# A change to a kernel

A Trainium2 kernel in raw Bass. Each change is traced through the code before it is run; then its result is given, and at the end why.

## The inputs

From the reference program:

~~~python
D_MODEL = 1024
BATCH = 1
SEQ = 256
DEPTH = 2
GRID_W = 64
CTX_LEN = 256
N_MIXERS = 2
N_GLA_LAYERS = (DEPTH + 1) // 2
N_MLA_LAYERS = DEPTH // 2
EPS = 1e-6
GLA_HEADS = 4
GLA_DK = D_MODEL // 2 // GLA_HEADS
GLA_DV = D_MODEL // GLA_HEADS
GLA_GATE_RANK = 16
GLA_GATE_NORMALIZER = 16.0
GLA_CHUNK = 64
GLA_IN = 2 * GLA_HEADS * GLA_DK + 2 * GLA_HEADS * GLA_DV
MLA_HEADS = 8
MLA_NOPE = 128
MLA_ROPE = 64
MLA_QK = MLA_NOPE + MLA_ROPE
MLA_V = 128
MLA_Q_RANK = 384
MLA_KV_RANK = 256
MLA_DOWN = MLA_Q_RANK + MLA_KV_RANK + MLA_ROPE
ROPE_THETA = 10000.0
ROPE_FREQS = MLA_ROPE // 4
Q_BLOCK = 128
D_FF = 2816
CONV_W = 3
DEPTH_2 = 1
HEAD_DIM = 64
ATTN_HEADS = 8
ATTN_W = ATTN_HEADS * HEAD_DIM
CONV_W_2 = 256
MEM_HEADS = 4
MEM_W = MEM_HEADS * HEAD_DIM
MIX_W = ATTN_W + CONV_W_2 + MEM_W
N_MEM = 256
DILATED_PATTERNS = ((128, 1), (512, 4), (2048, 16))
ROPE_THETA_2 = 500000.0
ROT_DIM = HEAD_DIM // 4
CONV_K = 31
FFN_CONV_K = 3
NORM_EPS = 1e-6
NEG_INF = -1e30
def setup_inputs(seed=0):
    out = dict(first_inputs(seed))
    for name, value in second_inputs(seed + 1).items():
        if name != "x":
            out[name + "_2"] = value
    return out
def setup_inputs(seed=0):
    import zlib
    import numpy as np
    out = dict(_drawn_inputs(seed))
    spreads = {}
    factors = {'gla_gate_b': 5.015,
     'gla_out_norm': 5.1,
     'mla_q_lora_norm': 8.0,
     'mla_kv_lora_norm': 8.0,
     'mla_q_norm': 8.0,
     'mla_k_norm': 8.0,
     'ffn_conv_b': 6.059,
     'mix_norm_g_2': 7.408,
     'mem_norm_g_2': 8.0,
     'q_norm_g_2': 8.0,
     'k_norm_g_2': 8.0,
     'mq_norm_g_2': 8.0,
     'mk_norm_g_2': 8.0,
     'conv_dw_b_2': 4.762,
     'conv_ln_g_2': 7.767,
     'conv_ln_b_2': 8.0,
     'ffn_norm_g_2': 3.95,
     'ffn_dw_b_2': 4.129}
    for name, (base, spread) in spreads.items():
        noise = np.random.default_rng([zlib.crc32(name.encode()), seed]).standard_normal(out[name].shape)
        drawn = base * np.exp(spread * noise) if base else spread * noise
        out[name] = __import__('jax').numpy.asarray(drawn.astype(out[name].dtype))
    for name, factor in factors.items():
        out[name] = (out[name] * factor).astype(out[name].dtype)
    return out
~~~

## The kernel

This version passes the check below. Parts that the changes do not touch are left out, as marked.

~~~python
from contextlib import ExitStack
import numpy as np
import concourse.bass as bass
from concourse import mybir
F32 = mybir.dt.float32
F32R = mybir.dt.float32r
I32 = mybir.dt.int32
U32 = mybir.dt.uint32
ACT = mybir.ActivationFunctionType
ALU = mybir.AluOpType
AX_X = mybir.AxisListType.X
P = 128
D = 1024
KD = D // P
T = 256
TT = 2 * T
EPS = 1e-6
RING = 4
RAWS = 8
LATE = 10
FF_T = 2816 // P
# ... lines 22 to 24 left out
GH, MH, AH, MEMH = 4, 8, 8, 4
# ... lines 26 to 57 left out
RAW_OF = []
# ... lines 59 to 89 left out
SUMMED = ["mix0", "ffn0", "mix1", "ffn1", "smix", "sffn"]
# ... lines 91 to 96 left out
NBANKS = {"mix0": ((6, 7), 7, (4, 5, 6)), "mix1": ((0, 1), 3, (4, 5, 6)), "smix": ((0,), 3, (4, 5, 6)),
          "ffn0": ((4, 5), 6, (3, 4, 5)), "ffn1": ((4, 5), 6, (3, 4, 5)), "sffn": ((7,), 6, None)}
HID_BANK = 6
# ... lines 100 to 116 left out
def build(nc, wstream, params, consts, x_in, ctx_in, mem_in, pos_in, w2_in, gla_c, mla_c, sec_c, out):
    with ExitStack() as ctx:
        def sem(name):
            return ctx.enter_context(nc.semaphore(name))
        S = {}
# ... lines 122 to 134 left out
        def sb(stack, name, shape, dt=F32):
            return stack.enter_context(nc.sbuf_tensor(name, shape, dt))
# ... lines 137 to 139 left out
        Hhi_ = sb(ctx, "Hhi_", [P, KD * TT + 128], F32R)
# ... lines 141 to 148 stand in the diff
        whi = sb(ctx, "whi", [P, RING, 1024], F32R)
# ... lines 150 to 154 left out
        amod = [sb(ctx, f"amod{L}", [P, 32]) for L in (0, 1)]
# ... lines 156 to 158 left out
        ps = ctx.enter_context(nc.psum_tensor("ps", [P, 8, 512], F32))
# ... lines 160 to 164 left out
            gv = sb(part, "gv", [P, 4, D])
            glac = sb(part, "glac", [P, 2 * P + TT])
            w2 = sb(part, "w2", [P, TT])
            z1 = sb(part, "z1", [P, TT])
            gcum = sb(part, "gcum", [P, 3, TT])
            gexp = sb(part, "gexp", [P, 3, TT])
# ... lines 171 to 181 left out
        with ExitStack() as part:
            sb(part, "gap_", [P, 80])
            of = sb(part, "of", [P, KD, TT])
            yhi = sb(part, "yhi", [P, KD, TT], F32R)
            ylo = sb(part, "ylo", [P, KD, TT], F32R)
# ... lines 187 to 194 stand in the diff
            Hf1 = sb(part, "Hf1", [P, KD, TT])
            mlac = sb(part, "mlac", [P, P + 2 * T])
# ... lines 197 to 206 stand in the diff
            gsc = sb(part, "gsc", [P, 2])
# ... lines 208 to 212 left out
        with ExitStack() as part:
            Pm = sb(part, "Pm", [P, 2, 2, TT])
            PTm = sb(part, "PTm", [P, 2, 4, T])
# ... lines 216 to 223 stand in the diff
            sqs = sb(part, "sqs", [P, 2, TT])
            rr = sb(part, "rr", [P, 2, TT])
            xg = sb(part, "xg", [P, 2, TT])
            svt = sb(part, "svt", [P, 2, TT])
# ... lines 228 to 232 left out
            Pb = sb(part, "Pb", [P, 3, 2, 2, T])
            PTb = sb(part, "PTb", [P, 2, 2, 2, T])
            bmx = sb(part, "bmx", [P, 3, 2, 2])
            bsum = sb(part, "bsum", [P, 3, 2, 2])
# ... lines 237 to 244 stand in the diff
        ones = con[:, CCOL["ones"]:CCOL["ones"] + P]
        blk64 = con[:, CCOL["blk64"]:CCOL["blk64"] + P]
        eps = con[:, CCOL["eps"]:CCOL["eps"] + 1]
        def pc(name, j=0, n=1):
            return par[:, PCOL[name] + j:PCOL[name] + j + n]
# ... lines 250 to 272 left out
        def lo_slot(pool, n, i=0):
            pool.wait_ge(S["hi_ready"], n + 1 + RAWS * i)
            r = RAW_OF[n] % RAWS
            nc.gpsimd.tensor_tensor(wlo[:, r, :], raw[:, r, :], whi[:, n % RING, :].bitcast(F32), ALU.subtract).then_inc(S["lo_ready"], 1)
        def slot_products(pe, n, i, hi_products, lo_products, signal=None):
            pe.wait_ge(S["hi_ready"], n + 1 + RAWS * i)
            for source, products in ((whi[:, n % RING], hi_products), (wlo[:, RAW_OF[n] % RAWS], lo_products)):
                if products is lo_products:
# ... lines 281 to 286 stand in the diff
        def tile_products(o, c0, k0, kn_, xhi, xlo, start, stop):
            his, los = [], []
            for k in range(kn_):
                c = c0 + k * P
                his.append((o, c, P, True, xhi(k0 + k), start and k == 0, False))
                his.append((o, c, P, True, xlo(k0 + k), False, False))
# ... lines 293 to 301 stand in the diff
        def first_tiles(pe, n, banks, xhi, xlo, ntok, norm):
            for s in range(len(banks)):
# ... lines 304 to 343 left out
        def norm_place(t, i, h):
            if t == "mix1":
                return ps[:, 4 + i % 2, 0:T]
            return ps[:, NBANKS[t][2][i % 3], h * T:(h + 1) * T]
        block = ctx.enter_context(nc.Block())
        counters = {"d": 0, "a": 0}
        def dlink(ins):
            counters["d"] += 1
            ins.then_inc(S["dve_step"], 1)
            nc.vector.wait_ge(S["dve_step"], counters["d"])
# ... lines 354 to 357 left out
        BATCHES = [(0, 0, 3), (0, 3, 4), (0, 4, 8), (0, 8, 12), (1, 0, 4), (1, 4, 8), (1, 8, 11), (1, 11, 12)]
# ... lines 359 to 400 left out
        def gain_scale(dve, L, n, batches, c0=0, c1=16):
# ... lines 402 to 412 left out
            nc.vector.tensor_tensor(cut(gain), x, cut(gain), ALU.add).then_inc(S["amod"], 1)
# ... lines 414 to 483 left out
        def totals(t):
            N = SUMMED.index(t)
# ... lines 486 to 519 left out
        def norm_act(act, t, src, ready, ntok, scale, shift, hi, lo):
# ... lines 521 to 526 left out
            for i, (k, halves) in enumerate(norm_items(t)):
                if t == "mix0" and k == 3:
                    mod_row(act, 1)
                if t == "mix1" and i == 11:
                    hi_slot(act, START["cq"] + RING)
                if t == "mix1" and 12 <= i < 15:
# ... lines 533 to 540 stand in the diff
                        ins = nc.scalar.activation(hi(k)[:, seg], x, ACT.Identity, bias=shift(k, h))
                ins.then_inc(S["n_hi"], 1)
        def norm_dve(dve, t, src, ready, ntok, scale, shift, hi, lo):
            N = NORMS.index(t)
# ... lines 545 to 548 left out
            def low(i):
# ... lines 550 to 557 stand in the diff
                        ins = nc.vector.scalar_tensor_tensor(lo(k)[:, seg], x, shift(k, h), hi(k)[:, seg].bitcast(F32),
                                                             ALU.add, ALU.subtract)
                ins.then_inc(S["n_lo"], 1)
            for i, (k, halves) in enumerate(items):
# ... lines 562 to 568 left out
                for h in halves:
                    seg = slice(h * T, (h + 1) * T)
                    ins = nc.vector.scalar_tensor_tensor(norm_place(t, i, h), src(k)[:, seg], scale(k, h),
                                                         ps[:, NBANKS[t][1], seg], ALU.mult, ALU.mult)
                ins.then_inc(S["n_xn"], 1)
# ... lines 574 to 579 stand in the diff
            firsts = 3 if ntok == TT else 2
# ... lines 581 to 597 left out
            for m in range(KD):
                pe.wait_ge(S[f"{t}_dn"], m + 1)
# ... lines 600 to 606 stand in the diff
                        pe.wait_ge(S[f"{t}_free"], 48)
# ... lines 608 to 611 left out
        def ffn_act(act, f, ntok):
# ... lines 613 to 615 left out
            def up_pair(q, i):
                act.wait_ge(S[f"{t}_pair"], i * 4 + q + 1)
                for j in (2 * q, 2 * q + 1):
# ... lines 619 to 622 left out
                    nc.scalar.activation(acc[:, j % 4, :], ps[:, j % 4, 0:ntok], ACT.Identity,
                                         scale=pdyn(f"cw{f}_1", i * 8 + j), bias=pdyn(f"cb{f}", i * 8 + j)).then_inc(S[f"{t}_u"], 1)
                    hi_slot(act, s0 + RING + j, i)
                act.wait_ge(S[f"{t}_free"], i * 8 + 4 + 2 * q + 2)
# ... lines 627 to 633 stand in the diff
# ... lines 634 to 651 left out
        def ffn_dve(dve, f, ntok, gate):
# ... lines 653 to 670 left out
            def product(q, i):
                dve.wait_ge(S[f"{t}_free"], i * 8 + 4 + 2 * q + 2)
                dve.wait_ge(S[f"{t}_s"], i * 4 + q + 1)
                hf = ps[:, HID_BANK, 0:ntok]
                nc.vector.tensor_tensor(hf, hf, uu[:, 2 * q % 4, :], ALU.mult).then_inc(S[f"{t}_hf"], 1)
# ... lines 676 to 683 stand in the diff
# ... lines 684 to 728 left out
        def mem_act(act, j):
# ... lines 730 to 737 left out
            if j == 4:
                for n, gain in enumerate((gsc2[:, 0:1], pc("g_sk"))):
                    nc.scalar.activation(gsw[:, n, :], secc[:, 0:P], ACT.Copy, scale=gain).then_inc(S["t_gsw"], 1)
# ... lines 741 to 744 left out
# ... lines 745 to 751 stand in the diff
# ... lines 752 to 758 left out
        def mem_rows(dve, ks):
            dve.wait_ge(S["e_rv"], 1)
            for k in ks:
                x = ps[:, 1 + k % 2, 0:T]
                if k >= 2:
# ... lines 764 to 770 stand in the diff
                y = ps[:, bank, (h * T if ntok == TT else 0):(h * T if ntok == TT else 0) + T]
# ... lines 772 to 777 left out
        def out_pe(pe, stage, xhi, xlo, ntok, signal, ready, step):
            s0 = START[stage]
            for m in range(KD):
                pe.wait_ge(signal, m + 1)
                if m == 0:
                    pe.wait_ge(S["hi_ready"], s0 + 1)
                    pe.wait_ge(S["lo_ready"], s0 + 1)
                    w, v = whi[:, s0 % RING], wlo[:, RAW_OF[s0] % RAWS]
                    for k in range(KD):
                        pe.wait_ge(ready, step * (k + 1))
                        c = slice(k * P, (k + 1) * P)
                        o = ps[:, 0, 0:ntok]
                        nc.tensor.matmul(o, w[:, c], xhi(k), start=k == 0, stop=False)
                        nc.tensor.matmul(o, w[:, c], xlo(k), start=False, stop=False)
                        mm = nc.tensor.matmul(o, v[:, c], xhi(k), start=False, stop=k == KD - 1)
                    mm.then_inc(S["slot_used"], 1)
                else:
                    column_tile(pe, s0 + m, m % 4, xhi, xlo, ntok)
        FOLLOWING = {"go": "ffn0", "mo": "ffn1", "so": "sffn"}
        def out_act(act, stage, ntok, signal):
            s0 = START[stage]
            nc.scalar.preload_act_table_set(LN_EXP)
            def after_residual(m):
                square(act, FOLLOWING[stage], m, ntok, signal)
# ... lines 802 to 808 stand in the diff
# ... lines 809 to 813 left out
        def out_dve(dve, stage, ntok, gate, signal, banks=(0, 1, 2, 3)):
            s0 = START[stage]
            def after_square(m):
# ... lines 817 to 823 stand in the diff
# ... lines 824 to 833 left out
        SC_BANK = (5, 3)
# ... lines 835 to 849 left out
        def gla_pe(pe):
            xhi, xlo = H(0, TT)
            n = START["gate"]
            first_tiles(pe, n, (n % 4, (n + 1) % 4), xhi, xlo, TT, "mix0")
# ... lines 854 to 872 left out
            for c in range(2):
# ... lines 874 to 876 left out
                for kp in range(4):
                    n = START["gv"] + 4 * c + kp
                    if c == 0 and kp == 0:
                        pe.wait_ge(S["hi_ready"], n + 1)
                        pe.wait_ge(S["lo_ready"], n + 1)
                        for tt in range(4):
                            pe.wait_ge(S["g_abs"], 5 + tt)
# ... lines 884 to 893 stand in the diff
                    for k2 in range(2):
# ... lines 895 to 901 stand in the diff
                    slot_products(pe, n, 0, his, los)
            pe.wait_ge(S["gvc"], 4)
            mod_products(pe, 0, 4)
            pe.wait_ge(S["gvc"], 8)
# ... lines 906 to 972 left out
            for m in range(8):
# ... lines 974 to 976 left out
                if m >= 3:
                    pe.wait_ge(S["g_y"], m - 2)
# ... lines 979 to 981 left out
# ... lines 982 to 1000 stand in the diff
                nc.scalar.activation(l, ps[:, 4 + m % 4, :], ACT.Abs, bias=pc("gate_b", m)).then_inc(S["g_abs"], 1)
# ... lines 1002 to 1065 left out
            for m in range(8):
                n = START["gr"] + m
                act.wait_ge(S["slot_used"], used(n))
# ... lines 1069 to 1075 stand in the diff
            out_act(act, "go", TT, S["go_x"])
        def gla_dve(dve):
# ... lines 1078 to 1124 left out
            def states(c):
# ... lines 1126 to 1130 left out
                for j in range(NB - 1):
# ... lines 1132 to 1136 left out
                    ins.then_inc(S["g_S"], 1)
                    dve.wait_ge(S["g_S"], (NB - 1) * c + j + 1)
            first(0)
            second(0)
# ... lines 1141 to 1147 stand in the diff
                    first(2)
# ... lines 1149 to 1161 left out
            for m in range(8):
# ... lines 1163 to 1171 stand in the diff
        MLA_NORM = [(0, 3, 7, 384, T), (3, 2, 6, 256, TT), (5, 1, 5, 64, TT)]
        UP = [(START["uq"] + j, None) for j in range(6)] + [(START[w] + j, half) for w in ("uk", "uv") for j in range(2) for half in range(2)]
        def mla_dst(m):
            name, j, ntok = MLA_SRC[m]
            return kpe[:, :] if name == "kpe" else (ckv if name == "ckv" else cq)[:, j, :]
# ... lines 1177 to 1187 left out
        def mla_pe(pe):
# ... lines 1189 to 1217 left out
            for s, (n, half) in enumerate(UP):
# ... lines 1219 to 1224 left out
                elif s == 6:
                    pe.wait_ge(S["m_clo"], 5)
                if s >= 2:
                    pe.wait_ge(S["m_ev"], s - 1)
                his, los = [], []
                if s < 10:
# ... lines 1231 to 1244 stand in the diff
                slot_products(pe, n, 0, his, los, signal=S["m_half"] if half == 0 else None)
# ... lines 1246 to 1284 left out
            def turns(p, qt):
                for e in range(2):
                    pe.wait_ge(S["a_pn"], 4 * p + 2 * qt + e + 1)
# ... lines 1288 to 1294 stand in the diff
                if h >= 2:
                    pe.wait_ge(S["a_oh"], 2 * (h - 1))
# ... lines 1297 to 1300 left out
            def out_part(tile, h0, h1):
                pe.wait_ge(S["hi_ready"], mo + tile + 1)
                pe.wait_ge(S["lo_ready"], mo + tile + 1)
# ... lines 1304 to 1312 stand in the diff
            mod_products(pe, 1, 8)
            mod_products(pe, 1, 9)
            pe.wait_ge(S["m_rot"], 2)
            pe.wait_ge(S["m_ev"], 14)
# ... lines 1317 to 1339 left out
        def mla_act(act):
# ... lines 1341 to 1359 left out
            for s, (n, half) in enumerate(UP):
                up_done(act, s)
                b = 2 * (s % 2)
                if s < 6:
# ... lines 1364 to 1366 left out
                    act.wait_ge(S["m_ev"], s + 1)
                    nc.scalar.activation(Hf1[:, s, :], mq[:, 2 * s:2 * s + 2, :], ACT.Square).then_inc(S["m_qsq"], 1)
                elif s < 10:
# ... lines 1370 to 1376 stand in the diff
                    down_std(2)
# ... lines 1378 to 1422 left out
        def mla_dve(dve):
            mod_bias(dve, 5)
            dlink(nc.vector.tensor_scalar(gsc[:, :], par[:, PCOL["g_qn"]:PCOL["g_qn"] + 2], 192.0 ** -0.5, None, ALU.mult))
            for g, (m0, cnt, bank, n, ntok) in enumerate(MLA_NORM):
# ... lines 1427 to 1429 left out
                for m in range(m0, m0 + cnt):
                    name, j, _n = MLA_SRC[m]
                    gain = {"ckv": pc("g_kvl", j), "kpe": pc("g_kr"), "cq": pc("g_ql", j)}[name]
                    nc.vector.scalar_tensor_tensor(mla_dst(m), mla_dst(m), gain, mrst[:, g, 0:ntok], ALU.mult, ALU.mult).then_inc(S["m_cn"], 1)
# ... lines 1434 to 1442 stand in the diff
                                               ALU.mult, ALU.mult).then_inc(S["m_qn"], 1)
            def key_squares(i):
                dve.wait_ge(S["m_ev"], 7 + i)
# ... lines 1446 to 1479 left out
            def rows(p, qt):
# ... lines 1481 to 1484 left out
                for e in range(2):
                    x = Pm[:, e, qt, :]
# ... lines 1487 to 1495 stand in the diff
            rows(0, 0)
# ... lines 1497 to 1511 left out
        NORMED = ["mk", "qm", "q01", "k01", "q23", "k23"]
# ... lines 1513 to 1516 left out
        TURN = (0, 5)
        SO_BANKS = (2, 3, 1, 4, 2, 3, 5, 4)
        def mixed(n):
# ... lines 1520 to 1526 stand in the diff
                    sums(between)
# ... lines 1528 to 1547 left out
            for kq in range(2):
                his, los = [], []
                for k4 in range(4):
# ... lines 1551 to 1557 stand in the diff
                slot_products(pe, START["mv"] + kq, 0, his, los)
# ... lines 1559 to 1592 left out
            for kp in range(4):
                his, los = [], []
                for k2 in range(2):
# ... lines 1596 to 1602 stand in the diff
                slot_products(pe, START["sv"] + kp, 0, his, los)
# ... lines 1604 to 1611 left out
            def out_part(tiles, n0, n1, final=False):
# ... lines 1613 to 1615 left out
                for n in range(n0, n1):
# ... lines 1617 to 1619 left out
                    else:
                        pe.wait_ge(S["s_ch"], 1)
                        ks = (4, 5)
                    for k in ks:
# ... lines 1624 to 1632 stand in the diff
            pe.wait_ge(S["s_ev"], 4)
# ... lines 1634 to 1682 left out
        def turns(pe, n):
            for e in range(2):
# ... lines 1685 to 1687 left out
# ... lines 1688 to 1694 stand in the diff
# ... lines 1695 to 1705 left out
        def sec_act(act):
# ... lines 1707 to 1732 left out
            def turned(n):
                for e in range(2):
# ... lines 1735 to 1737 left out
                    nc.scalar.activation(PTb[:, n % 2, e, :, :].rearrange("p k (q t) -> p q k t", t=P),
# ... lines 1739 to 1745 stand in the diff
            squares("mk")
            next_hi(START["mv"])
            act.wait_ge(S["slot_used"], used(START["mv"] + 1))
# ... lines 1749 to 1776 left out
# ... lines 1777 to 1783 stand in the diff
# ... lines 1784 to 1788 left out
            def conv_silu():
                act.wait_ge(S["s_cn"], 1)
                for j in range(2):
# ... lines 1792 to 1798 stand in the diff
# ... lines 1799 to 1838 left out
        def sec_dve(dve):
# ... lines 1840 to 1850 left out
            def two(ap):
                return ap.rearrange("p (a t) -> p a t", t=T)
# ... lines 1853 to 1883 left out
            def recips(n):
# ... lines 1885 to 1887 left out
# ... lines 1888 to 1894 stand in the diff
# ... lines 1895 to 1932 left out
# ... lines 1933 to 1939 stand in the diff
        def ada_col(L, part_):
            return lambda k, h: ada[L][:, 16 * part_ + 2 * k + h:16 * part_ + 2 * k + h + 1]
# ... lines 1942 to 1954 stand in the diff
                "smix": (half, [], T, g("g_smix"), None, *dsts[T]),
# ... lines 1956 to 2119 left out
def _pad(a, width=1024):
# ... lines 2121 to 2141 left out
    half = FF_T * P
# ... lines 2143 to 2199 left out
    half = FF_T * P
# ... lines 2201 to 2267 left out
~~~

## The check

Each version is built for the chip and then run in the instruction-level simulator with its race detector on. The run must end, and the outputs must be finite and agree with the reference within bounds. A version can fail by a data race, a semaphore race, a deadlock, NaN or inf, wrong values, a read of memory that it has not written, or a refusal by the build. The simulator fills memory that was never written with NaN and refuses most reads of bytes that still belong to an earlier tile. The race detector takes semaphore waits and drains, with what follows from them, as order. Queue order serves between TensorE's matmuls and transposes, except in the row-tile case below; on another engine it does not order a compute instruction's write after an earlier compute instruction's read, whatever the distance. It also counts as data races, when nothing orders them, two engines on one PSUM bank and 32-partition quadrant, reads included; two matmuls from different row tiles of one tiling mode into one bank and quadrant; and two Pool instructions in which different Q7 cores both read or both write the same 16 partitions, the cores being counted from each operand's start partition. A wait on an engine's compute instruction covers its earlier compute instructions. Most reads of SBUF or PSUM bytes last written under another tensor's name are refused, padding included.

## Change 1, to the kernel above

~~~diff
--- before.py
+++ after.py
@@ -141,8 +141,24 @@
         with ExitStack() as same:
             Haside_lo = sb(same, "Haside_lo", [P, MOD_UNIT, 1024])
         Hlo_ = sb(ctx, "Hlo_", [P, KD * TT + 128], F32R)
-        Hhi, Hlo = (x[:, 0:KD * TT].rearrange("p (k t) -> p k t", t=TT) for x in (Hhi_, Hlo_))
-        Nhi, Nlo = (x[:, 48:48 + KD * TT].rearrange("p (k t) -> p k t", t=TT) for x in (Hhi_, Hlo_))
+        def woven(x):
+            return x.rearrange("p (k a i) -> p k i a", a=2, i=T)
+        def woven_pairs(x):
+            rows = x[:, :, :].rearrange("p k t -> p (k t)").rearrange("p (m a s i) -> p m s i a", a=2, s=2, i=P)
+            return lambda k, odd=None: rows[:, k // 2, k % 2] if odd is None else rows[:, k, odd]
+        def in_turn(x):
+            return x.rearrange("p (i a) -> p i a", a=2)
+        def in_two_turns(x):
+            return x.rearrange("p (i b a) -> p i b a", b=2, a=2)
+        def two_turns(x):
+            return x.rearrange("p (b a i) -> p i b a", b=2, a=2)
+        def in_order(x):
+            return x.rearrange("p (a i) -> p a i", a=2)
+        def out_of_turn(x):
+            return x.rearrange("p (i a) -> p a i", a=2)
+        Hhi, Hlo = (woven(x[:, 0:KD * TT]) for x in (Hhi_, Hlo_))
+        Fhi, Flo = (x[:, 0:KD * TT].rearrange("p (k t) -> p k t", t=TT) for x in (Hhi_, Hlo_))
+        Nhi, Nlo = (woven(x[:, 48:48 + KD * TT]) for x in (Hhi_, Hlo_))
         with ExitStack() as same:
             raw = sb(same, "raw", [P, RAWS, 1024])
         wlo = sb(ctx, "wlo", [P, RAWS, 1024], F32R)
@@ -187,8 +203,8 @@
             sb(part, "glac_", [P, 2 * P + TT])
         with ExitStack() as part:
             sb(part, "gap_f", [P, 80])
-            hidhi = sb(part, "hidhi", [P, FF_T, TT], F32R)
-            hidlo = sb(part, "hidlo", [P, FF_T, TT], F32R)
+            hidhi = woven(sb(part, "hidhi", [P, FF_T * TT], F32R)[:, :])
+            hidlo = woven(sb(part, "hidlo", [P, FF_T * TT], F32R)[:, :])
             u = sb(part, "u", [P, 4, TT])
             cs = sb(part, "cs", [P, KD, 38])
         with ExitStack() as part:
@@ -197,10 +213,10 @@
             cq = sb(part, "cq", [P, 3, T])
             ckv = sb(part, "ckv", [P, 2, TT])
             kpe = sb(part, "kpe", [P, TT])
-            cqhi = sb(part, "cqhi", [P, 3, T], F32R)
-            cqlo = sb(part, "cqlo", [P, 3, T], F32R)
-            ckvhi = sb(part, "ckvhi", [P, 2, TT], F32R)
-            ckvlo = sb(part, "ckvlo", [P, 2, TT], F32R)
+            cqsplit = woven_pairs(sb(part, "cqsplit", [P, 6, T], F32R))
+            cqhi, cqlo = cqsplit, lambda k: cqsplit(3 + k)
+            ckvhi = woven(sb(part, "ckvhi", [P, 2 * TT], F32R)[:, :])
+            ckvlo = woven(sb(part, "ckvlo", [P, 2 * TT], F32R)[:, :])
             mq = sb(part, "mq", [P, 12, T])
             kn = sb(part, "kn", [P, MH, TT])
             mv = sb(part, "mv", [P, 4, D])
@@ -216,8 +232,8 @@
         with ExitStack() as part:
             Paside = sb(part, "Paside", [P, MOD_UNIT, 1024])
         with ExitStack() as part:
-            hidhi1 = sb(part, "hidhi1", [P, FF_T, T], F32R)
-            hidlo1 = sb(part, "hidlo1", [P, FF_T, T], F32R)
+            hidhi1 = woven_pairs(sb(part, "hidhi1", [P, FF_T, T], F32R))
+            hidlo1 = woven_pairs(sb(part, "hidlo1", [P, FF_T, T], F32R))
             u1 = sb(part, "u1", [P, 4, T])
         with ExitStack() as part:
             sq_ = sb(part, "sq_", [P, 12, T])
@@ -237,8 +253,8 @@
             brec = sb(part, "brec", [P, 3, 2, 2])
             memx = sb(part, "memx", [P, KD, T])
             sb(part, "gap_s", [P, 16])
-            memhi = sb(part, "memhi", [P, KD, T], F32R)
-            memlo = sb(part, "memlo", [P, KD, T], F32R)
+            memhi = woven_pairs(sb(part, "memhi", [P, KD, T], F32R))
+            memlo = woven_pairs(sb(part, "memlo", [P, KD, T], F32R))
             secc = sb(part, "secc", [P, P + 2 * T])
             gsw = sb(part, "gsw", [P, 2, P])
         ident = con[:, CCOL["ident"]:CCOL["ident"] + P]
@@ -281,6 +297,8 @@
                     pe.wait_ge(S["lo_ready"], n + 1 + RAWS * i)
                 for o, c0, width, stationary, other, start, stop in products:
                     w = source[:, c0:c0 + width]
+                    if width == TT:
+                        w = w.rearrange("p (a i) -> p i a", a=2)
                     a, b = (w, other) if stationary else (other, w)
                     mm = nc.tensor.matmul(o, a, b, start=start, stop=stop)
             mm.then_inc(signal or S["slot_used"], 1)
@@ -293,9 +311,9 @@
                 los.append((o, c, P, True, xhi(k0 + k), False, stop and k == kn_ - 1))
             return his, los
         def H(t0, n):
-            return (lambda k: Hhi[:, k, t0:t0 + n]), (lambda k: Hlo[:, k, t0:t0 + n])
+            return (lambda k: Hhi[:, k, t0 // 2:(t0 + n) // 2]), (lambda k: Hlo[:, k, t0 // 2:(t0 + n) // 2])
         def N(t0, n):
-            return (lambda k: Nhi[:, k, t0:t0 + n]), (lambda k: Nlo[:, k, t0:t0 + n])
+            return (lambda k: Nhi[:, k, t0 // 2:(t0 + n) // 2]), (lambda k: Nlo[:, k, t0 // 2:(t0 + n) // 2])
         def column_tile(pe, n, bank, xhi, xlo, ntok, i=0, at=0):
             his, los = tile_products(ps[:, bank, at:at + ntok], 0, 0, KD, xhi, xlo, True, True)
             slot_products(pe, n, i, his, los)
@@ -533,8 +551,8 @@
                     down_evict(act, i - 12)
                 act.wait_ge(S["n_xn"], NORM_FIRST[t] + i + 1)
                 for h in halves:
-                    seg = slice(h * T, (h + 1) * T)
-                    x = norm_place(t, i, h)
+                    seg = slice(h * P, (h + 1) * P)
+                    x = in_turn(norm_place(t, i, h))
                     if shift is None:
                         ins = nc.scalar.activation(hi(k)[:, seg], x, ACT.Copy)
                     else:
@@ -550,8 +568,8 @@
                 k, halves = items[i]
                 dve.wait_ge(S["n_hi"], first + i + 1)
                 for h in halves:
-                    seg = slice(h * T, (h + 1) * T)
-                    x = norm_place(t, i, h)
+                    seg = slice(h * P, (h + 1) * P)
+                    x = in_turn(norm_place(t, i, h))
                     if shift is None:
                         ins = nc.vector.tensor_tensor(lo(k)[:, seg], x, hi(k)[:, seg].bitcast(F32), ALU.subtract)
                     else:
@@ -574,6 +592,8 @@
                 if i >= 1:
                     low(i - 1)
             low(len(items) - 1)
+        def hid_row(x, ntok, q, i=0):
+            return x[:, i * 4 + q] if ntok == TT else x(i * 2 + q // 2, q % 2)
         def ffn_pe(pe, f, ntok, norm):
             s0, t = START[f"up{f}"], f"f{f}"
             xhi, xlo = H(0, TT) if ntok == TT else N(T, T)
@@ -600,7 +620,7 @@
                 for part_, (k0, kn_) in enumerate(((0, 8), (8, 8), (16, 6))):
                     pe.wait_ge(S[f"{t}_pair"], 2 + k0 + kn_)
                     his, los = tile_products(ps[:, 4 + m % 4, 0:ntok], 0, k0, kn_,
-                                             lambda k: hi[:, k, :], lambda k: lo[:, k, :],
+                                             lambda k: hid_row(hi, ntok, k), lambda k: hid_row(lo, ntok, k),
                                              part_ == 0, part_ == 2)
                     slot_products(pe, d0 + 3 * m + part_, 0, his, los)
                     if f == 0 and 3 * m + part_ in DN0_UNITS:
@@ -627,7 +647,7 @@
                 act.wait_ge(S[f"{t}_pair"], i * 4 + q + 2)
                 nc.scalar.activation(ps[:, HID_BANK, 0:ntok], acc[:, (2 * q + 1) % 4, :], ACT.Silu).then_inc(S[f"{t}_s"], 1)
                 act.wait_ge(S[f"{t}_hf"], i * 4 + q + 1)
-                nc.scalar.activation(hi[:, i * 4 + q, :], ps[:, HID_BANK, 0:ntok], ACT.Copy).then_inc(S[f"{t}_hi"], 1)
+                nc.scalar.activation(hid_row(hi, ntok, q, i), in_turn(ps[:, HID_BANK, 0:ntok]), ACT.Copy).then_inc(S[f"{t}_hi"], 1)
             for q in range(2):
                 up_pair(q, 0)
             with act.Fori(0, 5) as i:
@@ -676,8 +696,7 @@
             def product_low(q, i):
                 hf = ps[:, HID_BANK, 0:ntok]
                 dve.wait_ge(S[f"{t}_hi"], i * 4 + q + 1)
-                k = i * 4 + q
-                nc.vector.tensor_tensor(lo[:, k, :], hf, hi[:, k, :].bitcast(F32), ALU.subtract).then_inc(S[f"{t}_pair"], 1)
+                nc.vector.tensor_tensor(hid_row(lo, ntok, q, i), in_turn(hf), hid_row(hi, ntok, q, i).bitcast(F32), ALU.subtract).then_inc(S[f"{t}_pair"], 1)
             if f == 0:
                 mod_bias(dve, 4)
                 gain_scale(dve, 1, 0, 5)
@@ -745,7 +764,7 @@
             if 7 <= j < 7 + KD:
                 k = j - 7
                 act.wait_ge(S["e_xn"], k + 1)
-                nc.scalar.activation(memhi[:, k, :], ps[:, 1 + k % 2, 0:T], ACT.Copy).then_inc(S["e_hi"], 1)
+                nc.scalar.activation(memhi(k), in_turn(ps[:, 1 + k % 2, 0:T]), ACT.Copy).then_inc(S["e_hi"], 1)
         def mem_totals(dve, ks):
             total = rstd[:, T:TT]
             for k in ks:
@@ -764,7 +783,7 @@
                     dve.wait_ge(S["e_lo"], k - 1)
                 nc.vector.scalar_tensor_tensor(x, memx[:, k, :], pc("g_mem", k), ps[:, 3, 0:T], ALU.mult, ALU.mult).then_inc(S["e_xn"], 1)
                 dve.wait_ge(S["e_hi"], k + 1)
-                nc.vector.tensor_tensor(memlo[:, k, :], x, memhi[:, k, :].bitcast(F32), ALU.subtract).then_inc(S["e_lo"], 1)
+                nc.vector.tensor_tensor(memlo(k), in_turn(x), memhi(k).bitcast(F32), ALU.subtract).then_inc(S["e_lo"], 1)
         def add_residual(m, bank, ntok, gate, signal):
             for h in range(2 - ntok // T, 2):
                 x = XT[:, m, h * T:(h + 1) * T]
@@ -802,7 +821,7 @@
                 if stage == "so":
                     y = ps[:, SO_BANKS[m], 0:T]
                     nc.scalar.activation(XT[:, m, T:TT], y, ACT.Copy)
-                    nc.scalar.activation(Nhi[:, m, T:TT], y, ACT.Copy, scale=pc("g_sffn", m)).then_inc(S["n_hi"], 1)
+                    nc.scalar.activation(Nhi[:, m, P:T], in_turn(y), ACT.Copy, scale=pc("g_sffn", m)).then_inc(S["n_hi"], 1)
             for m in range(KD):
                 if m >= 1:
                     after_residual(m - 1)
@@ -817,7 +836,7 @@
                 square_total(dve, FOLLOWING[stage], m, ntok)
                 if stage == "so":
                     dve.wait_ge(S["n_hi"], NORM_FIRST["sffn"] + m + 1)
-                    nc.vector.scalar_tensor_tensor(Nlo[:, m, T:TT], ps[:, banks[m], 0:T], pc("g_sffn", m), Nhi[:, m, T:TT].bitcast(F32),
+                    nc.vector.scalar_tensor_tensor(Nlo[:, m, P:T], in_turn(ps[:, banks[m], 0:T]), pc("g_sffn", m), Nhi[:, m, P:T].bitcast(F32),
                                                    ALU.mult, ALU.subtract).then_inc(S["n_lo"], 1)
             for m in range(KD):
                 dve.wait_ge(S["slot_used"], used(s0 + m))
@@ -884,10 +903,11 @@
                             pe.wait_ge(S["g_zd"], 5 + tt)
                             o = ps[:, banks[tt], :]
                             for k in range(2):
-                                a, b, w = Hhi[:, k, tt * P:(tt + 1) * P], Hlo[:, k, tt * P:(tt + 1) * P], slice(k * 512, k * 512 + 512)
-                                nc.tensor.matmul(o, a, whi[:, n % RING, w], start=k == 0, stop=False)
-                                nc.tensor.matmul(o, b, whi[:, n % RING, w], start=False, stop=False)
-                                mm = nc.tensor.matmul(o, a, wlo[:, RAW_OF[n] % RAWS, w], start=False, stop=False)
+                                a, b, w = Fhi[:, k, tt * P:(tt + 1) * P], Flo[:, k, tt * P:(tt + 1) * P], slice(k * 512, k * 512 + 512)
+                                v, w = (x.rearrange("p (a i) -> p i a", a=2) for x in (whi[:, n % RING, w], wlo[:, RAW_OF[n] % RAWS, w]))
+                                nc.tensor.matmul(o, a, v, start=k == 0, stop=False)
+                                nc.tensor.matmul(o, b, v, start=False, stop=False)
+                                mm = nc.tensor.matmul(o, a, w, start=False, stop=False)
                         mm.then_inc(S["slot_used"], 1)
                         continue
                     his, los = [], []
@@ -895,7 +915,7 @@
                         k = 2 * kp + k2
                         for tt in range(4):
                             o = ps[:, banks[tt], :]
-                            a, b = Hhi[:, k, tt * P:(tt + 1) * P], Hlo[:, k, tt * P:(tt + 1) * P]
+                            a, b = Fhi[:, k, tt * P:(tt + 1) * P], Flo[:, k, tt * P:(tt + 1) * P]
                             his.append((o, k2 * 512, 512, False, a, k == 0, False))
                             his.append((o, k2 * 512, 512, False, b, False, False))
                             los.append((o, k2 * 512, 512, False, a, False, k == KD - 1))
@@ -982,19 +1002,19 @@
                 if m == 5:
                     mod_products(pe, 1, 0)
             mod_products(pe, 1, 1)
-            out_pe(pe, "go", lambda k: yhi[:, k, :], lambda k: ylo[:, k, :], TT, S["go_x"], S["g_y"], 1)
+            out_pe(pe, "go", lambda k: yhi[:, k, :].rearrange("p (a i) -> p i a", a=2), lambda k: ylo[:, k, :].rearrange("p (a i) -> p i a", a=2), TT, S["go_x"], S["g_y"], 1)
         def gla_act(act):
             n = START["gate"]
             act.wait_ge(S["slot_used"], used(n))
             for r in (0, 64):
-                ins = nc.scalar.activation(z1[r:r + 64, :], ps[0:64, n % 4, :], ACT.Copy)
+                ins = nc.scalar.activation(in_order(z1[r:r + 64, :]), out_of_turn(ps[0:64, n % 4, :]), ACT.Copy)
             ins.then_inc(S["z1"], 1)
             hi_slot(act, n + RING)
             for m in range(8):
                 n = START["gq"] + m
                 act.wait_ge(S["slot_used"], used(n))
                 dst = gq[:, m, :] if m < 4 else gk[:, m - 4, :]
-                nc.scalar.activation(dst, ps[:, n % 4, :], ACT.Copy, scale=float(P) ** -0.5 if m < 4 else 1.0).then_inc(S["gqk"], 1)
+                nc.scalar.activation(in_order(dst), out_of_turn(ps[:, n % 4, :]), ACT.Copy, scale=float(P) ** -0.5 if m < 4 else 1.0).then_inc(S["gqk"], 1)
                 hi_slot(act, n + RING)
                 act.wait_ge(S["g_z"], m + 1)
                 l = Hf0[:, m, :]
@@ -1069,7 +1089,7 @@
                 y = ps[:, GR_BANK[m % 3], :]
                 nc.scalar.activation(y, y, ACT.Silu).then_inc(S["g_sr"], 1)
                 act.wait_ge(S["g_vec"], m + 1)
-                nc.scalar.activation(yhi[:, m, :], y, ACT.Copy).then_inc(S["g_yh"], 1)
+                nc.scalar.activation(two_turns(yhi[:, m, :]), in_two_turns(y), ACT.Copy).then_inc(S["g_yh"], 1)
                 if m + 3 < 8:
                     out_gain(m + 3)
                 hi_slot(act, n + RING)
@@ -1141,7 +1161,7 @@
             for c in range(2):
                 dve.wait_ge(S["slot_used"], used(START["gv"] + 4 * c + 3))
                 for tt in range(4):
-                    nc.vector.tensor_copy(gv[:, tt, c * 512:(c + 1) * 512], ps[:, (4 if c == 0 else 0) + tt, :]).then_inc(S["gvc"], 1)
+                    nc.vector.tensor_copy(in_order(gv[:, tt, c * 512:(c + 1) * 512]), out_of_turn(ps[:, (4 if c == 0 else 0) + tt, :])).then_inc(S["gvc"], 1)
                 if c == 0:
                     first(1)
                     second(1)
@@ -1163,9 +1183,9 @@
                 y = ps[:, GR_BANK[m % 3], :]
                 dve.wait_ge(S["g_oc"], m + 1)
                 dve.wait_ge(S["g_sr"], m + 1)
-                nc.vector.tensor_tensor(y, y, gexp[:, m % 3, :], ALU.mult).then_inc(S["g_vec"], 1)
+                nc.vector.tensor_tensor(in_turn(y), in_turn(y), gexp[:, m % 3, :].rearrange("p (a i) -> p i a", a=2), ALU.mult).then_inc(S["g_vec"], 1)
                 dve.wait_ge(S["g_yh"], m + 1)
-                nc.vector.tensor_tensor(ylo[:, m, :], y, yhi[:, m, :].bitcast(F32), ALU.subtract).then_inc(S["g_y"], 1)
+                nc.vector.tensor_tensor(two_turns(ylo[:, m, :]), in_two_turns(y), two_turns(yhi[:, m, :]).bitcast(F32), ALU.subtract).then_inc(S["g_y"], 1)
             out_dve(dve, "go", TT, (0, 2), S["go_x"])
         MLA_SRC = [("cq", 0, T), ("cq", 1, T), ("cq", 2, T), ("ckv", 0, TT), ("ckv", 1, TT), ("kpe", 0, TT)]
         DOWN_BANK = (0, 1, 7, 6, 0, 1)
@@ -1231,14 +1251,14 @@
                     hi, lo, kt, ntok = (cqhi, cqlo, 3, T) if s < 6 else (ckvhi, ckvlo, 2, TT)
                     for t2 in range(2):
                         a, b = tile_products(ps[:, bank + t2, 0:ntok], (t2 + 2 * (half or 0)) * kt * P, 0, kt,
-                                             lambda k: hi[:, k, :], lambda k: lo[:, k, :], True, True)
+                                             *((hi, lo) if s < 6 else ((lambda k: hi[:, k]), (lambda k: lo[:, k]))), True, True)
                         his += a
                         los += b
                 else:
                     for k in range(2):
                         for t2 in range(2):
-                            tok = slice((2 * half + t2) * P, (2 * half + t2 + 1) * P)
-                            o, a, b = ps[:, bank + t2, :], ckvhi[:, k, tok], ckvlo[:, k, tok]
+                            tok = slice(t2 * P, (t2 + 1) * P)
+                            o, a, b = ps[:, bank + t2, :], ckvhi[:, k, tok, half], ckvlo[:, k, tok, half]
                             his.append((o, k * 512, 512, False, a, k == 0, False))
                             his.append((o, k * 512, 512, False, b, False, False))
                             los.append((o, k * 512, 512, False, a, False, k == 1))
@@ -1288,7 +1308,7 @@
                     if p >= 1 or qt == 1:
                         pe.wait_ge(S["a_pt"], 4 * p + 2 * qt + e - 1)
                     for kt in range(4):
-                        mm = nc.tensor.transpose(ps[:, 4 + e, kt * P:(kt + 1) * P], Pm[:, e, qt, kt * P:(kt + 1) * P], ident)
+                        mm = nc.tensor.transpose(ps[:, 4 + e, kt * P:(kt + 1) * P], out_of_turn(Pm[:, e, qt, :])[:, kt // 2, kt % 2 * P:kt % 2 * P + P], ident)
                 mm.then_inc(S["a_t"], 1)
             def outputs(h):
                 pe.wait_ge(S["a_pt"], 4 * (h // 2) + 3 + h % 2)
@@ -1304,9 +1324,9 @@
                 for h in range(h0, h1):
                     pe.wait_ge(S["a_oh"], 2 * (h + 1))
                     o, n, c = ps[:, tile, 0:T], (mo + tile) % RING, slice(h * P, (h + 1) * P)
-                    nc.tensor.matmul(o, whi[:, n, c], Nhi[:, h, 0:T], start=h == 0, stop=False)
-                    nc.tensor.matmul(o, whi[:, n, c], Nlo[:, h, 0:T], start=False, stop=False)
-                    mm = nc.tensor.matmul(o, wlo[:, RAW_OF[mo + tile] % RAWS, c], Nhi[:, h, 0:T], start=False, stop=h == MH - 1)
+                    nc.tensor.matmul(o, whi[:, n, c], Nhi[:, h, 0:P], start=h == 0, stop=False)
+                    nc.tensor.matmul(o, whi[:, n, c], Nlo[:, h, 0:P], start=False, stop=False)
+                    mm = nc.tensor.matmul(o, wlo[:, RAW_OF[mo + tile] % RAWS, c], Nhi[:, h, 0:P], start=False, stop=h == MH - 1)
                     if h == MH - 1:
                         mm.then_inc(S["slot_used"], 1)
             keep_running(pe, 7, 4)
@@ -1370,7 +1390,8 @@
                     nc.scalar.activation(kn[:, 2 * (s - 6):2 * (s - 6) + 2, :], ps[:, b:b + 2, :], ACT.Copy).then_inc(S["m_ev"], 1)
                 else:
                     c0 = 512 * ((s - 10) // 2)
-                    nc.scalar.activation(mv[:, 2 * half:2 * half + 2, c0:c0 + 512], ps[:, b:b + 2, :], ACT.Copy).then_inc(S["m_ev"], 1)
+                    nc.scalar.activation(mv[:, 2 * half:2 * half + 2, c0:c0 + 512].rearrange("p t (a i) -> p t a i", a=2),
+                                         ps[:, b:b + 2, :].rearrange("p t (i a) -> p t a i", a=2), ACT.Copy).then_inc(S["m_ev"], 1)
                 if half != 0 and n + RING < START["mo"]:
                     hi_slot(act, n + RING)
                 if s == 0:
@@ -1434,9 +1455,9 @@
                     dve.wait_ge(S["m_cn"], m + 1)
                     if name == "kpe":
                         continue
-                    hi, lo = (ckvhi, ckvlo) if name == "ckv" else (cqhi, cqlo)
-                    dlink(nc.vector.tensor_copy(hi[:, j, :], mla_dst(m)))
-                    nc.vector.tensor_tensor(lo[:, j, :], mla_dst(m), hi[:, j, :].bitcast(F32), ALU.subtract).then_inc(S["m_clo"], 1)
+                    hi, lo = (ckvhi[:, j], ckvlo[:, j]) if name == "ckv" else (cqhi(j), cqlo(j))
+                    dlink(nc.vector.tensor_copy(hi, in_turn(mla_dst(m))))
+                    nc.vector.tensor_tensor(lo, in_turn(mla_dst(m)), hi.bitcast(F32), ALU.subtract).then_inc(S["m_clo"], 1)
             def query_norm(j):
                 x = mq[:, 2 * j:2 * j + 2, :]
                 nc.vector.scalar_tensor_tensor(x, x, gsc[:, 0:1] if j < 4 else gsc[:, 1:2], query_root(j).rearrange("p (a t) -> p a t", t=T),
@@ -1487,9 +1508,9 @@
                     nc.vector.tensor_scalar(x, x, arec[:, qt, e:e + 1], None, ALU.mult).then_inc(S["a_pn"], 1)
             def split_out(h):
                 dve.wait_ge(S["a_o"], h + 1)
-                nc.vector.tensor_copy(Nhi[:, h, 0:T], ps[:, 6 + h % 2, 0:T]).then_inc(S["a_oh"], 1)
+                nc.vector.tensor_copy(Nhi[:, h, 0:P], in_turn(ps[:, 6 + h % 2, 0:T])).then_inc(S["a_oh"], 1)
                 dve.wait_ge(S["a_oh"], 2 * h + 1)
-                nc.vector.tensor_tensor(Nlo[:, h, 0:T], ps[:, 6 + h % 2, 0:T], Nhi[:, h, 0:T].bitcast(F32), ALU.subtract).then_inc(S["a_oh"], 1)
+                nc.vector.tensor_tensor(Nlo[:, h, 0:P], in_turn(ps[:, 6 + h % 2, 0:T]), Nhi[:, h, 0:P].bitcast(F32), ALU.subtract).then_inc(S["a_oh"], 1)
             maxes(0, 0)
             key_norm(2)
             maxes(0, 1)
@@ -1520,7 +1541,7 @@
             return HEADS[n] if HEADS[n] < 4 else HEADS[n] + 2
         def sec_pe(pe):
             xhi, xlo = N(T, T)
-            mhi, mlo = (lambda k: memhi[:, k, :]), (lambda k: memlo[:, k, :])
+            mhi, mlo = memhi, memlo
             def pair(name, slot, hi, lo, between=None):
                 column_tile(pe, slot, SBANK[name], hi, lo, T)
                 if between is not None:
@@ -1551,7 +1572,7 @@
                     k = 4 * kq + k4
                     for tt in range(2):
                         o = ps[:, (2, 7)[tt], 0:T]
-                        a, b = (x[:, k, tt * P:(tt + 1) * P] for x in (memhi, memlo))
+                        a, b = (x(k)[:, :, tt] for x in (memhi, memlo))
                         his.append((o, k4 * T, T, False, a, k == 0, False))
                         his.append((o, k4 * T, T, False, b, False, False))
                         los.append((o, k4 * T, T, False, a, False, k == KD - 1))
@@ -1596,7 +1617,7 @@
                     k = 2 * kp + k2
                     for tt in range(2):
                         o = ps[:, (1, 4)[tt], :]
-                        a, b = (x[:, k, T + tt * P:T + (tt + 1) * P] for x in (Nhi, Nlo))
+                        a, b = (x[:, k, P:T, tt] for x in (Nhi, Nlo))
                         his.append((o, k2 * 512, 512, False, a, k == 0, False))
                         his.append((o, k2 * 512, 512, False, b, False, False))
                         los.append((o, k2 * 512, 512, False, a, False, k == KD - 1))
@@ -1624,9 +1645,9 @@
                         for s in tiles:
                             o, r, q, c = ps[:, SO_BANKS[s], 0:T], (so + s) % RING, RAW_OF[so + s] % RAWS, slice(k * P, (k + 1) * P)
                             last = final and n == n1 - 1
-                            nc.tensor.matmul(o, whi[:, r, c], Nhi[:, k, 0:T], start=n == 0, stop=False)
-                            nc.tensor.matmul(o, whi[:, r, c], Nlo[:, k, 0:T], start=False, stop=False)
-                            mm = nc.tensor.matmul(o, wlo[:, q, c], Nhi[:, k, 0:T], start=False, stop=last)
+                            nc.tensor.matmul(o, whi[:, r, c], Nhi[:, k, 0:P], start=n == 0, stop=False)
+                            nc.tensor.matmul(o, whi[:, r, c], Nlo[:, k, 0:P], start=False, stop=False)
+                            mm = nc.tensor.matmul(o, wlo[:, q, c], Nhi[:, k, 0:P], start=False, stop=last)
                             if last:
                                 mm.then_inc(S["slot_used"], 1)
             pe.wait_ge(S["s_xg"], 4)
@@ -1688,7 +1709,7 @@
                 for qt in range(2):
                     for kt in range(2):
                         c = (2 * qt + kt) * P
-                        mm = nc.tensor.transpose(ps[:, TURN[e], c:c + P], Pb[:, n % 3, e, qt, kt * P:(kt + 1) * P], ident)
+                        mm = nc.tensor.transpose(ps[:, TURN[e], c:c + P], out_of_turn(Pb[:, n % 3, e, qt, :])[:, kt], ident)
                 mm.then_inc(S["b_t"], 1)
         def outputs(pe, n):
             g = HEADS[n]
@@ -1739,7 +1760,7 @@
                                          ps[:, TURN[e], :].rearrange("p (q k t) -> p q k t", q=2, k=2), ACT.Copy).then_inc(S["b_pt"], 1)
             def out_high(n):
                 act.wait_ge(S["b_o"], n + 1)
-                nc.scalar.activation(Nhi[:, mixed(n), 0:T], ps[:, 7, 0:T], ACT.Copy).then_inc(S["b_ohi"], 1)
+                nc.scalar.activation(Nhi[:, mixed(n), 0:P], in_turn(ps[:, 7, 0:T]), ACT.Copy).then_inc(S["b_ohi"], 1)
             nc.scalar.preload_act_table(ACT.Sigmoid)
             next_hi(START["mk"])
             next_hi(START["mk"] + 1)
@@ -1777,7 +1798,7 @@
             exps(2)
             act.wait_ge(S["slot_used"], used(START["sv"] + 3))
             for tt in range(2):
-                ins = nc.scalar.activation(svt[:, tt, :], ps[:, (1, 4)[tt], :], ACT.Copy)
+                ins = nc.scalar.activation(in_order(svt[:, tt, :]), out_of_turn(ps[:, (1, 4)[tt], :]), ACT.Copy)
             ins.then_inc(S["s_vc"], 1)
             def conv_squares():
                 act.wait_ge(S["s_xc"], 1)
@@ -1792,7 +1813,7 @@
                     nc.scalar.activation(ps[:, 6, j * T:(j + 1) * T], cacc[:, j, :], ACT.Silu, scale=pc("ln_g", j),
                                          bias=pc("ln_b", j)).then_inc(S["s_cs"], 1)
                 act.wait_ge(S["s_cs"], 2)
-                nc.scalar.activation(Nhi[:, 4:6, 0:T], ps[:, 6, :].rearrange("p (a t) -> p a t", t=T), ACT.Copy).then_inc(S["s_chi"], 1)
+                nc.scalar.activation(Nhi[:, 4:6, 0:P], ps[:, 6, :].rearrange("p (k i a) -> p k i a", k=2, a=2), ACT.Copy).then_inc(S["s_chi"], 1)
             turned(0)
             next_hi(START["sv"] + 3)
             conv_squares()
@@ -1888,7 +1909,7 @@
                 nc.vector.reciprocal(brec[:, n % 3, :, :], bsum[:, n % 3, :, :]).then_inc(S["b_rec"], 1)
             def out_low(n):
                 dve.wait_ge(S["b_ohi"], n + 1)
-                nc.vector.tensor_tensor(Nlo[:, mixed(n), 0:T], ps[:, 7, 0:T], Nhi[:, mixed(n), 0:T].bitcast(F32), ALU.subtract).then_inc(S["b_oh"], 1)
+                nc.vector.tensor_tensor(Nlo[:, mixed(n), 0:P], in_turn(ps[:, 7, 0:T]), Nhi[:, mixed(n), 0:P].bitcast(F32), ALU.subtract).then_inc(S["b_oh"], 1)
             dlink(nc.vector.memset(cpad[:, :, :], 0.0))
             dve.wait_ge(S["s_gg"], 1)
             nc.vector.tensor_tensor(cpad[:, :, 15:15 + T], two(ps[:, 3, :]), two(sgg[:, :]), ALU.mult).then_inc(S["s_pad"], 1)
@@ -1933,7 +1954,7 @@
             recips(5)
             out_low(3)
             dve.wait_ge(S["s_chi"], 1)
-            nc.vector.tensor_tensor(Nlo[:, 4:6, 0:T], two(ps[:, 6, :]), Nhi[:, 4:6, 0:T].bitcast(F32), ALU.subtract).then_inc(S["s_ch"], 1)
+            nc.vector.tensor_tensor(Nlo[:, 4:6, 0:P], ps[:, 6, :].rearrange("p (k i a) -> p k i a", k=2, a=2), Nhi[:, 4:6, 0:P].bitcast(F32), ALU.subtract).then_inc(S["s_ch"], 1)
             out_low(4)
             out_low(5)
             out_dve(dve, "so", T, None, S["so_x"], SO_BANKS)
@@ -1942,13 +1963,14 @@
         def norms(t):
             full = lambda k: XT[:, k, :]
             half = lambda k: XT[:, k, T:TT]
-            dsts = {TT: (lambda k: Hhi[:, k, :], lambda k: Hlo[:, k, :]), T: (lambda k: Nhi[:, k, T:TT], lambda k: Nlo[:, k, T:TT])}
+            dsts = {TT: (lambda k: Hhi[:, k], lambda k: Hlo[:, k]), T: (lambda k: Nhi[:, k, P:T], lambda k: Nlo[:, k, P:T])}
+            first_rows = lambda x: (lambda k: x[:, k, :].rearrange("p (i a) -> p i a", a=2))
             am_ = lambda L, n: (lambda k, h: amod[L][:, 16 * n + 2 * k + h:16 * n + 2 * k + h + 1])
             am1 = lambda L, n: (lambda k, h: amod[L][:, 16 * n + 2 * k + 1:16 * n + 2 * k + 2])
             ad1 = lambda L, n: (lambda k, h: ada[L][:, 16 * n + 2 * k + 1:16 * n + 2 * k + 2])
             g = lambda name: (lambda k, h: pc(name, k))
             return {
-                "mix0": (full, [(S["amod"], 2)], TT, am_(0, 0), ada_col(0, 0), *dsts[TT]),
+                "mix0": (full, [(S["amod"], 2)], TT, am_(0, 0), ada_col(0, 0), first_rows(Fhi), first_rows(Flo)),
                 "ffn0": (full, [(S["amod"], 4)], TT, am_(0, 1), ada_col(0, 3), *dsts[TT]),
                 "mix1": (full, [(S["amod"], 5)], TT, am_(1, 0), ada_col(1, 0), *dsts[TT]),
                 "ffn1": (half, [(S["amod"], 6)], T, am1(1, 1), ad1(1, 3), *dsts[T]),
~~~

### Trace

1. The diff, hunk by hunk.
- H/N views: `woven` puts `(a i)` memory behind `[k, i, a]` indices. `Fhi/Flo` are the plain rows over the same `Hhi_`/`Hlo_`.
- `hidhi/hidlo`, `ckvhi/ckvlo`: woven. `cqhi/cqlo` become one `cqsplit`. `hidhi1/hidlo1` and `memhi/memlo` become `woven_pairs` functions.
- `slot_products`: 512-wide weight slices are read as `p i a`. `H`, `N`: token ranges are halved.
- `norm_act`/`norm_dve`, `hid_row`, memory rows, `so` residual: writes through `in_turn`.
- `gv` products, GLA evictions, `yhi/ylo`, `go` operands.
- MLA: up products, `mv` eviction, transposes of `Pm`, `split_out`, mo products.
- Second block: mem values, `sv`, so products, transposes of `Pb`, `svt`, conv rows, `out_high`/`out_low`.
- `norms`: `mix0` goes to `first_rows(Fhi)`, the others to woven rows. No wait or increment is changed.

2. Space. `hidhi` is FF_T*TT = 11264 elements before and after. `cqsplit` is 6*256 = 1536 = 2*3*256. `ckvhi` is 2*512. Total growth is zero, and every name written is the name read, `cqsplit` included: both its halves are written by the `tensor_copy`/subtract pair in the MLA norm loop.

3. `woven`. Element (k, i, a) lies at 512k + 256a + i. With a source `in_turn`, token 2i+a goes there. A read of `Hhi[:, k, t0//2:(t0+n)//2]` yields order (i, a), which is t0..t0+n-1. For N(256, 256): i runs 128..255, at 128..255 and 384..511 of the row, tokens 256..511. The 0:P half takes 0..127 and 256..383. Do the halves collide? The address sets are disjoint byte for byte, so no old order is lost.

4. `woven_pairs`. Flat address is 512m + 256a + 128s + i, with k = 2m+s. k=0: 0..127 and 256..383. k=1: 128..255 and 384..511. K is 22, 8 and 6, all even. `cqlo` k=0 is row 3: m=1, s=1; `cqhi` k=2 is m=1, s=0. These are disjoint. Loop index in `hid_row`: for i=0, q=3, x(1, 1) is row 3; for i=3, q=2, x(7, 0) is row 14; for i=4, q=5, x(10, 1) is row 21, the last. The reader uses i=0, q=k: k=21 gives x(10, 1). Writer and reader agree.

5. Norm shapes. `norm_place` is 256 columns, so `in_turn` gives [P,128,2]. `hi(k)[:, seg]` with seg 0:128 or 128:256 on [P,256,2] gives the same. For T, `Nhi[:, k, P:T]` is [P,128,2] and needs seg 0:128, h=0, as its 256-token row did before. The DVE product still uses its own `seg` of T against `src(k)`; that loop is outside `low`, so it is unaffected.

6. `mix0` is the odd one: it stores in natural order, yet `gla_pe` reads through H(0, TT). Is the order wrong? The read (i, a) fetches address 256a+i, which is token 256a+i, so PSUM column 2i+a holds token 256a+i. `in_order(dst)` from `out_of_turn(ps)` sends column 2i+a to dst 256a+i. z1, gq and gk come out natural. Column 5 (i=2, a=1) holds token 258 and lands at 258. `gv` takes stationary `Fhi` tiles, tokens tt*128.., natural as well.

7. GLA output. y has column 2i+a for token 256a+i; gexp is natural and viewed (a i)->(i a), so each column meets its token. `two_turns(yhi)` = `in_two_turns(y)`: column 4i+2b+a goes to address 256b+128a+i. That column holds token 256a+2i+b. Operand read: column 2i'+a' comes from 256a'+i' with a'=b, i'=128a+i, so column 256a+2i+b. This is exactly the token, so the residual add into `XT` is natural. `ylo` uses the same views.

8. Weights of width 512. Output column 2i+a comes from weight column 256a+i. Users with woven moving weights 512 wide are gv, uv and sv. gv: `in_order(gv...)` from `out_of_turn(ps)`. uv: `"p t (i a) -> p t a i"` into (a i). sv: `in_order(svt)`. The mem values have width T = 256 and are not woven, so they need no reordering. Stationary slices are P wide and never hit `width == TT`. In the first gv slot, the generator's outermost iterable is evaluated with the old slice `w` before `v, w` are assigned, and `w` is a new slice for each k.

9. MLA keys. `ckvhi[:, k, tok, half]`: tile 2*half+t2, partition p is key 2(128*t2+p)+half. The transpose takes a = kt//2, i = 128*(kt%2)+p, key 2i+a. For kt=3: a=1, i=128+p, key 257+2p; the mv tile half=1, t2=1 gives 2(128+p)+1 = 257+2p. Equal. Key products read `ckvhi[:, k]` in token order, so the score columns in Pm are natural.

10. Second block. mem: `x(k)[:, :, tt]` gives keys 2p+tt. sv: `Nhi[:, k, P:T, tt]` gives local tokens 2p+tt. `out_of_turn(Pb)[:, kt]` gives keys 2i+kt for both kinds of head. `mixed(n)` rows and conv rows 4:6 are written into 0:P in (i, a) order and read as `Nhi[:, k, 0:P]`, natural output. The conv source splits into k, i, a at 256k+2i+a, correct.

11. Operand legality. The deepest patterns have three free dimensions: two_turns (steps 1, 256, 128), conv (512, 1, 256), the mv eviction. The Trainium skill gives the two-tensor Vector instruction three 3-D patterns, with partitions counted separately, so the ones that `tensor_tensor` uses fit; the ScalarE ones, the mv eviction among them, likely fit too. PSUM writes stay 4-byte and partitions stay in dim 0. Matmul outputs keep at most 512 columns in one bank with equal counts; the moving operand is [P,256,2] against a flat output. Whether the builder insists on equal ranks for matmul is not printed; the counts agree.

12. Races. Semaphore counts and PSUM banks are unchanged. In-place `in_turn(y)` walks y in the same contiguous order. `memlo(k)` waits `e_hi` k+1 as before; `lo` of `hid_row` waits `hi` of the same row. Interleaved rows share a span yet no byte. Hhi and Nhi are offset by 48, and with the woven view the footprint in a row changes: `split_out` writes Nhi 0..127 and 256..383 instead of 0..255. It waits for `a_o`, attention outputs that depend on the down projections that read H, so the older readers are ordered before it.

13. Unseen lines could slice `Hhi` directly by tokens, which the printed text cannot settle; the visible uses of `Hhi` go through `H`, `Fhi` or the woven rows in `norms`. The riskiest new access is the read of natural `mix0` rows through the woven view, closed by `in_order`/`out_of_turn` at z1, gq, gk and by the two-turn store of `yhi`. No fault was found; the forecast is a pass, with the remaining doubt on matmul operand rules and the omitted lines.

Verdict before the run: it passes the check (chance of passing: 83 in 100).

### Result

The version passed the check. It also gave the right result on a Trainium2 chip.

## Why change 1 passed

A near version read memory that it had not written, or went out of bounds:

~~~text
RuntimeError: Attempt to read data for sbuf tensor cs (id: 55) accessed memory that's potentially conflicting with
  - mrq (line 136, 
~~~

From that version to this one:

~~~diff
--- before.py
+++ after.py
@@ -214,6 +214,6 @@
             ckv = sb(part, "ckv", [P, 2, TT])
             kpe = sb(part, "kpe", [P, TT])
-            cqhi = woven_pairs(sb(part, "cqhi", [P, 4, T], F32R))
-            cqlo = woven_pairs(sb(part, "cqlo", [P, 4, T], F32R))
+            cqsplit = woven_pairs(sb(part, "cqsplit", [P, 6, T], F32R))
+            cqhi, cqlo = cqsplit, lambda k: cqsplit(3 + k)
             ckvhi = woven(sb(part, "ckvhi", [P, 2 * TT], F32R)[:, :])
             ckvlo = woven(sb(part, "ckvlo", [P, 2 * TT], F32R)[:, :])
~~~

`woven_pairs` splits a tensor as `(m a s i)` with `a=2, s=2, i=P`, so rows come in pairs of 512 elements and an odd count cannot be viewed. The query split has three high and three low rows. `cqsplit` joins them into six: m is 3, `cqhi` uses rows 0 to 2 and `cqlo` rows 3 to 5. Row 2 (m=1, s=0) and row 3 (m=1, s=1) interleave without sharing a byte. The size stays 6*256*4 = 6144 bytes per partition, equal to the old two tensors of 3*256, so every tensor declared after it keeps its address.

The near version padded each half to four rows: 8*256*4 = 8192 bytes, 2048 more. That moves the later tensors of that part. Its message names a read of `cs` meeting bytes held under `mrq`. `cs` lives in the separate part with `hidhi`, and the parts evidently share addresses. `mrq`'s declaration is left out; likely it follows `cqlo` and was pushed onto `cs`. The refusal of a read of bytes last written under another tensor's name is the check's own rule and the message's; the lack of growth is from the code.

The order of tokens is also right in each pair of views, such as `in_turn` on writes and `[:, k, i, a]` on reads; the run passed on the chip too.

The trace in hindsight. Step 2 decided it: it recounts `cqsplit` as "6*256 = 1536 = 2*3*256" and finds zero growth, which is what the near version broke. It treated this as a matter of space and did not say that growth would shift later tensors onto bytes that another part still reads. Step 4 shows that the interleaved rows are disjoint. Step 12's order between `split_out` and the older readers of H rested on left-out lines, and step 11 left the rank of the matmul operands open; step 13 left unseen slices of `Hhi` open. The pass settles these for this build, and the right result on the chip agrees.

To carry over. When a buffer is regrouped or padded to suit a view, recount its bytes per partition against the old tensors. Where several stacks share addresses, even 2048 bytes of growth can put a later tensor onto bytes that another part still reads.
